# A change to a kernel

A Trainium2 kernel in Tile. Each change is traced through the code before it is run; then its result is given, and at the end why.

## The inputs

From the reference program:

~~~python
D_MODEL = 1024
BATCH = 1
SEQ = 512
DEPTH = 2
GRID_W = 64
CTX_LEN = 256
HEAD_DIM = 64
SCALE = HEAD_DIM ** -0.5
ROPE_HALF = HEAD_DIM // 2
ROPE_FREQS = HEAD_DIM // 4
ROPE_THETA = 10000.0
Q_BLOCK = 128
A_HEADS = 8
A_KV_HEADS = 2
B_HEADS = 8
B_KV_HEADS = 2
WINDOW = 128
C_HEADS = 8
NA_ROWS = 8
NA_COLS = 16
D_HEADS = 8
DECAY_LORA = 64
ICLR_LORA = 64
GATE_LORA = 128
GN_EPS = 64e-5
RMS_EPS = 1e-6
NEG_INF = -1e30
FFN_HIDDEN = -(-8 * D_MODEL // (3 * 256)) * 256
A_Q = A_HEADS * HEAD_DIM
A_KV = A_KV_HEADS * HEAD_DIM
B_Q = B_HEADS * HEAD_DIM
B_KV = B_KV_HEADS * HEAD_DIM
C_W = C_HEADS * HEAD_DIM
D_W = D_HEADS * HEAD_DIM
EVEN_WIDTHS = (A_Q, A_KV, A_KV, B_Q, B_KV, B_KV)
EVEN_IN = A_Q + 2 * A_KV + B_Q + 2 * B_KV
EVEN_MIX = A_Q + B_Q
D_SHIFT_W = 3 * D_W + DECAY_LORA + ICLR_LORA + GATE_LORA
ODD_IN = 3 * C_W + D_SHIFT_W
ODD_MIX = C_W + D_W
N_EVEN = (DEPTH + 1) // 2
N_ODD = DEPTH // 2
_first_inputs = first_inputs
_narrow_inputs = first_inputs
N_MOD = 6
def setup_inputs(seed=0):
    out = dict(first_inputs(seed))
    for name, value in second_inputs(seed + 1).items():
        if name != "x":
            out[name + "_2"] = value
    return out
def setup_inputs(seed=0):
    import zlib
    import numpy as np
    out = dict(_drawn_inputs(seed))
    spreads = {}
    factors = {'rpb_c': 3.354, 'ln_x_b': 2.758, 'norm_g_2': 3.632, 'ssd_conv_b_2': 7.589, 'ssd_d_2': 8.0}
    for name, (base, spread) in spreads.items():
        noise = np.random.default_rng([zlib.crc32(name.encode()), seed]).standard_normal(out[name].shape)
        drawn = base * np.exp(spread * noise) if base else spread * noise
        out[name] = jnp.asarray(drawn.astype(out[name].dtype))
    for name, factor in factors.items():
        out[name] = (out[name] * factor).astype(out[name].dtype)
    return out
~~~

## The kernel

This version passes the check below. Parts that the changes do not touch are left out, as marked.

~~~python
from contextlib import ExitStack
import numpy as np
import concourse.bacc as bacc
import concourse.bass as bass
import concourse.tile as tile
from concourse import bass_utils, mybir
F32 = mybir.dt.float32
F32R = mybir.dt.float32r
AF = mybir.ActivationFunctionType
ALU = mybir.AluOpType
AX = mybir.AxisListType
PSUM = bass.MemoryType.PSUM
P = 128
D = 1024
# ... lines 15 to 25 left out
def _cols(v):
    return np.ascontiguousarray(np.asarray(v, np.float32).reshape(-1, P).T)
def _fm(x):
    t, d = x.shape
    return np.ascontiguousarray(x.T.reshape(d // P, P, t).transpose(1, 0, 2))
def _wt(w, n=P):
    k, m = w.shape
    return np.ascontiguousarray(w.reshape(k // P, P, m // n, n).transpose(2, 1, 0, 3))
def _rows(w):
    return np.ascontiguousarray(w.T.reshape(-1, P, w.shape[0]))
def _consts():
# ... lines 37 to 39 left out
    c["ones"] = np.full((P, P), 1.0 / D)
# ... lines 41 to 77 left out
    t = np.arange(64)[:, None]
    s = np.arange(64)[None, :]
    res = []
    for d in range(2):
        ms = []
        for l in range(6):
            b = 1 << l
            m = (t // b % 2 == 1) & (s // b == t // b - 1)
            m = m if d == 0 else m.T
            if l:
                m = np.pad(m.T.reshape(64, -1, 2, b)[:, :, 1 - d].reshape(64, 32), ((0, 0), (0, 32)))
            ms.append(m)
        ms.append(t < s if d == 0 else t > s)
        ms.append(t <= s if d == 0 else t >= s)
        res.append(np.concatenate([np.tile(m, (2, 1)) for m in ms], axis=1))
    return np.asarray(res, np.float32)
def _na_bias(rpb):
    q = np.arange(P)
    k = np.arange(384)
    res = []
    for q0, k0, n in ((0, 0, 256), (16, 0, 384), (48, 32, 256)):
        c, r = (q0 + q // 8)[:, None], (q % 8)[:, None]
        kc, kr = (k0 + k[:n] // 8)[None, :], (k[:n] % 8)[None, :]
        st = np.clip(c - 8, 0, 48)
        ok = (kc >= st) & (kc < st + 16)
        g = rpb[:, kr - r + 7, np.where(ok, kc - c + 15, 0)]
        res.append(np.where(ok[None], g, np.float32(BIG)))
    return np.ascontiguousarray(np.concatenate(res, axis=2))
def _concat(d):
    off, at = {}, 0
    for k, v in d.items():
        off[k] = (at, v.shape[1])
        at += v.shape[1]
    return off, np.ascontiguousarray(np.concatenate(list(d.values()), axis=1))
def _even_order():
    qa, ka, va, qb, kb, vb = 0, 512, 640, 768, 1280, 1408
    return np.concatenate([np.arange(s, s + n) for s, n in
                           ((ka, 128), (kb, 128), (qa, 512), (qb, 512), (va, 128), (vb, 128))])
def _ffn_in(w):
    n = w.shape[1] // 2
    g, u = _wt(w[:, :n]), _wt(w[:, n:])
    return np.ascontiguousarray(np.stack([g, u], axis=1))
def pack(i):
    a = {k: np.asarray(v, np.float32) for k, v in i.items()}
    d, v = {}, {}
# ... lines 123 to 132 stand in the diff
        d[f"wfi_1_{l}"] = _ffn_in(a["w_ffn_in"][l])
        d[f"wfo_1_{l}"] = _wt(a["w_ffn_out"][l])
    v["gout_1"] = _cols(a["norm_out"])
    w = a["w_in_even"][0][:, _even_order()]
    d["we_in"] = _wt(w)
    d["rope"] = _rope()
    d["we_out"] = _wt(a["w_out_even"][0])
    v["qg"] = np.tile(a["q_norm_a"][0], 2)[:, None]
    v["kg"] = np.tile(a["k_norm_a"][0], 2)[:, None]
    v["sink"] = np.tile(a["sink_b"][0][None, :], (P, 1))
    w = a["w_in_odd"][0]
    d["wo_in"] = _wt(w)
    d["wo_out"] = _wt(np.concatenate([a["w_out_odd"][0, :512], a["w_out_odd"][0, 512:][_turned()]]))
    d["nabias"] = _na_bias(a["rpb_c"][0])
    d["rmask"] = _rwkv_masks()
    v["mu"] = _cols(a["shift_mu"][0])
    lora = np.zeros((P, 2, 2, 512), np.float32)
    lora[:64, :, 0] = a["decay_w2"][0].transpose(1, 0, 2)
    lora[64, :, 0] = a["decay_w0"][0]
    lora[:64, :, 1] = a["iclr_a2"][0].transpose(1, 0, 2)
    lora[64, :, 1] = a["iclr_a0"][0]
    d["lora"] = lora
    d["g2"] = np.ascontiguousarray(a["gate_g2"][0][:, _turned()])
    v["k_k"] = _cols(a["k_k"][0])
    v["k_a"] = _cols(a["k_a"][0])
    v["r_k"] = _cols(a["r_k"][0].reshape(-1))
    v["lnw"] = _cols(a["ln_x_w"][0][_turned()])
    v["lnb"] = _cols(a["ln_x_b"][0][_turned()])
    d["c2T"] = _fm(a["ctx_2"][0])
    for l in range(2):
        d[f"wmod_2_{l}"] = _rows(a["mod_w_2"][l])
        d[f"bmod_2_{l}"] = _cols(a["mod_b_2"][l])
        v[f"gmix_2_{l}"] = _cols(a["norm_g_2"][l, 0])
        v[f"gffn_2_{l}"] = _cols(a["norm_g_2"][l, 1])
        d[f"wfi_2_{l}"] = _ffn_in(a["ffn_w_in_2"][l])
        d[f"wfo_2_{l}"] = _wt(a["ffn_w_out_2"][l])
    v["gout_2"] = _cols(a["final_norm_g_2"])
    w = a["ab_w_in_2"][0]
    k_, v_, lr_, q_, r_, u_, g_ = np.split(w, [256, 768, 800, 1056, 1568, 2080], axis=1)
    lr_ = np.pad(lr_, ((0, 0), (0, 96)))
    d["wa_in"] = _wt(np.concatenate([g_, u_, k_, q_, v_, r_, lr_], axis=1))
    d["wa_out"] = _wt(a["ab_w_out_2"][0])
    gate = np.zeros((P, 2, 256), np.float32)
    gate[0:16, 0] = a["ab_gate_w_2"][0, 0]
    gate[16:32, 1] = a["ab_gate_w_2"][0, 1]
# ... lines 178 to 182 left out
    d["spw"] = np.ascontiguousarray(a["ab_spatial_w_2"][0].transpose(2, 0, 1))
    w = a["ssd_w_in_2"][0]
    w = np.concatenate([w[:, :3136], np.zeros((D, 64), np.float32), w[:, 3136:]], axis=1)
    d["ws_in"] = _wt(w)
    d["ws_out"] = _wt(a["ssd_w_out_2"][0])
    vs = {}
    vs["cw"] = np.concatenate([_cols(a["ssd_conv_w_2"][0, j]) for j in range(5)], axis=1)
    vs["cb"] = _cols(a["ssd_conv_b_2"][0])
# ... lines 191 to 201 left out
def run(steps):
    for _ in steps:
        pass
def chain(products):
    after = iter(())
# ... lines 207 to 214 left out
def weave(base, other, per=1):
# ... lines 216 to 224 left out
class Prog:
    def pool(self, es, name, bufs, side="left", **k):
        return es.enter_context(self.tc.tile_pool(name=name, bufs=bufs, side=side, reuse_waits="tile", **k))
    def __init__(self, tc, aps, off, es):
# ... lines 229 to 236 left out
        self.fill_q, self.weight_engine = [], nc.vector
# ... lines 238 to 247 left out
    def v(self, name):
        return self.at[name]
# ... lines 250 to 270 left out
    def load_w(self, dr, kt, n=P, split=1, wp=None):
# ... lines 272 to 274 left out
        nc.sync.dma_start(out=w if split == 1 else w.rearrange("p (m k) n -> p m k n", m=split), in_=dr)
# ... lines 276 to 290 left out
    def dense(self, dr, kt, act, segs):
        hi, lo = self.load_w(dr, kt)
        return self.dense_w((lambda k: hi[:, k, :], lambda k: lo[:, k, :]), kt, act, segs)
    def dense_pair(self, drs, kt, act, segss, wide=False, by_seg=False):
        ah, al = act
        ws = [dr if isinstance(dr, tuple) else self.load_w(dr, kt) for dr in drs]
        if wide:
            outs = [[t[:, 0:n] if i == 0 else t[:, 512:512 + n] for i, (_, n) in enumerate(segs)]
                    for segs, t in ((segs, self.bank2()) for segs in segss)]
        else:
            outs = [[self.bank(n) for _, n in segs] for segs in segss]
# ... lines 302 to 309 left out
                    yield
        return outs, steps()
    def last_pair(self, drs, kt, act, segs, mod, i_g):
        base = min(t for t, _ in segs) // TX * TX
        outs, st = self.dense_pair(drs, kt, act, [[(t - base, n) for t, n in segs]] * 2, by_seg=True)
        for i, seg in enumerate(segs):
            for k in range(kt):
                next(st)
                if i and k == kt // 2:
                    self.norm_early(segs[i - 1])
            for j in range(2):
                self.residual(KD - 2 + j, (seg,), (outs[j][i],), mod, i_g, True)
        self.norm_early(segs[-1])
    def dense_steps(self, dr, kt, act, segs, done):
        if isinstance(dr, tuple):
            whi, wlo = dr
        else:
            whi, wlo = self.load_w(dr, kt)
            yield
        ah, al = act
        outs = [self.bank(n) for _, n in segs]
        for k in range(kt):
            for w, x, s, e in ((whi, ah, k == 0, False), (whi, al, False, False), (wlo, ah, False, k == kt - 1)):
                for o, (t0, n) in zip(outs, segs):
                    self.nc.tensor.matmul(o, w[:, k], x[:, k, t0:t0 + n], start=s, stop=e)
            if k < kt - 1:
                yield
        yield done(outs)
    def plan_steps(self, gens, units, total):
        steps = chain(gens)
        def pump(i):
            for _ in range(total * (i + 1) // units - total * i // units):
                next(steps, None)
        return pump, lambda: run(steps)
    def dense_w(self, w, kt, act, segs):
        ah, al = act
        outs = [self.bank(n) for _, n in segs]
        acts = [((lambda k, t0=t0, n=n: ah[:, k, t0:t0 + n]), (lambda k, t0=t0, n=n: al[:, k, t0:t0 + n]))
                for t0, n in segs]
        self.mm3(outs, w, acts, kt)
        return outs
    def mod_start(self, pool):
        nc = self.nc
        cv = self.v("c_1").rearrange("p (k i) -> p k i", i=2)
        st = pool.tile([P, KD, 32], F32, name="st_1")
# ... lines 355 to 387 stand in the diff
        bm = self.v("bmod_1_0")
        def step(n, bufs=None):
            ps = self.bank_t() if bufs is None else self.bank()
            for kk in range(2):
                if bufs is None:
                    w = self.wk.tile([P, 4, 256], F32, tag="wmod", name="wmod")
                    nc.sync.dma_start(out=w, in_=dr[n][:, 4 * kk:4 * kk + 4])
                else:
                    w = bufs[kk]
                for g in range(4):
                    nc.tensor.matmul(ps[32 * g:32 * g + 32, 0:256], st[:, 4 * kk + g, :], w[:, g, :],
                                     start=kk == 0, stop=kk == 1)
            e = self.wk.tile([P, TX], F32, tag="sq", name="mode", bufs=3)[:, 0:256] if bufs is None else bufs[2]
            nc.scalar.copy(e, ps[:, 0:256])
            pt = self.bank_t()
            for j in range(2):
                nc.tensor.transpose(pt[:, 128 * j:128 * j + 128], e[:, 128 * j:128 * j + 128], self.c("ident"))
            o = out[:, 2 * n:2 * n + 2, :]
            nc.vector.tensor_reduce(out=o, in_=pt[:, 0:256].rearrange("p (j g r) -> p j r g", j=2, g=4)[:, :, 0:2, :],
# ... lines 407 to 413 stand in the diff
    def gain(self, name, mod, i0, out=None, at=slice(0, KD)):
        g = out if out is not None else self.big.tile([P, KD, 2], F32, tag="gains", name=f"gs_{name}", bufs=2)
        self.nc.vector.scalar_tensor_tensor(out=g[:, at], in0=mod[:, i0:i0 + 8][:, at], scalar=1.0,
                                            in1=self.v(name)[:, at].unsqueeze(2).to_broadcast([P, at.stop - at.start, 2]),
                                            op0=ALU.add, op1=ALU.mult)
        return g
    def lnexp(self):
        self.tc.keep_in_program_order(self.nc.scalar.preload_act_table_set("natural_log_exp_and_others"))
    def sum_squares(self, seg, scratch):
        nc = self.nc
        t0, n = seg
        acc = self.acc[:, t0:t0 + n]
        for k in range(KD):
            sq = scratch()[:, :n] if k else acc
            nc.scalar.activation(out=sq, in_=self.xs(k, seg), func=AF.Square)
            if k:
                nc.vector.tensor_tensor(out=acc, in0=acc, in1=sq, op=ALU.add)
        self.summed.add(t0)
    def rstd(self, seg, out=None):
        nc = self.nc
        if seg[0] in self.normed:
            return self.acc[:, seg[0]:seg[0] + seg[1]]
        t0, n = seg
        if t0 not in self.summed:
            self.sum_squares(seg, lambda: self.wk.tile([P, TX], F32, tag="sq", name="sq", bufs=3))
        self.summed.remove(t0)
        ps = self.bank(n)
        nc.tensor.matmul(ps, self.c("ones"), self.acc[:, t0:t0 + n], start=True, stop=True)
        return self.rsqrt(ps, n, out)
    def rsqrt_fine(self, ps, n):
        nc = self.nc
        r = self.rsqrt(ps, n)
        t = self.wk.tile([P, TX], F32, tag="sq", name="nw", bufs=3)[:, :n]
        nc.vector.scalar_tensor_tensor(out=t, in0=ps, scalar=self.c("eps"), in1=r, op0=ALU.add, op1=ALU.mult)
        nc.vector.scalar_tensor_tensor(out=t, in0=t, scalar=-0.5, in1=r, op0=ALU.mult, op1=ALU.mult)
        nc.vector.scalar_tensor_tensor(out=r, in0=t, scalar=1.5, in1=r, op0=ALU.add, op1=ALU.mult)
        return r
    def rsqrt(self, ps, n, out=None):
        nc = self.nc
        r = self.wk.tile([P, TX], F32, tag="rs", name="rs")[:, :n] if out is None else out
        nc.scalar.activation(out=r, in_=ps, func=AF.Ln, bias=self.c("eps"))
        nc.scalar.activation(out=r, in_=r, func=AF.Exp, scale=-0.5)
        return r
    def norm_steps(self, hi, lo, segs, gs, mod, i_sh, cm=False, rstd=None, by_seg=True):
        base = min(t for t, _ in segs) // TX * TX
        if any(t0 not in self.summed | self.normed for t0, _ in segs):
# ... lines 460 to 501 left out
    def residual(self, m, segs, pss, mod, i_g, sums=False):
# ... lines 503 to 509 left out
    def squares(self, m, segs, pss):
# ... lines 511 to 516 left out
        if self.fold:
            todo.append((self.fold[0], self.fold[1][:, m:m + 1], [self.bank(n) for _, n in segs]))
# ... lines 519 to 523 left out
        if m:
            for acc, _, pss in todo:
# ... lines 526 to 532 left out
    def folded(self, gs):
# ... lines 534 to 540 left out
        def rstd(seg):
# ... lines 542 to 545 left out
            ps = [self.bank(n) for _ in range(2)]
            for p, z in zip(ps, (self.acc, acc)):
                nc.tensor.matmul(p, self.c("ones"), z[:, t0:t0 + n], start=True, stop=True)
            la, w = (self.wk.tile([P, TX], F32, tag="rs", name="rs")[:, :n] for _ in range(2))
# ... lines 550 to 565 left out
    def ffn(self, blk, l, mod, gs, segs, first, last, ahead=None):
        nc = self.nc
        loc = [(t0 - segs[0][0], n) for t0, n in segs]
        nt = sum(n for _, n in segs)
        wi, wo = self.a[f"wfi_{blk}_{l}"], self.a[f"wfo_{blk}_{l}"]
        with ExitStack() as es:
# ... lines 572 to 585 left out
            (pg, pu), st = self.dense_pair(pair, KD, (hi, lo), (first, first), by_seg=True)
            run(self.norm_steps(hi, lo, first, gs, mod, 24))
            if self.fold:
                self.sum_squares(SEG_C, lambda: gp.tile([P, TX], F32, tag="g", name="sq"))
            if ahead:
                self.fill_q = self.mod_dots(*ahead, hp)
            j0 = 0
            for nj in (8, 7, 7):
                ah = hp.tile([P, 8, nt], F32R, tag="ah", name="ah")
                al = hp.tile([P, 8, nt], F32R, tag="al", name="al")
                for j in range(nj):
# ... lines 597 to 601 left out
                    for (t0, n), g_, u_ in zip(loc if j0 + j else first, pg, pu):
# ... lines 603 to 606 left out
                    self.fill((j0 + j) % 4 != 3)
                ends = j0 + nj == 22
                for m in range(KD - 2 * ends):
                    po = self.dense(wo[m][:, j0:j0 + nj], nj, (ah, al), loc)
                    self.residual(m, segs, po, mod, 40, ends)
                    if nj == 8 or m < 4:
                        self.fill(m % 2)
# ... lines 614 to 616 left out
            assert not self.fill_q
# ... lines 618 to 673 left out
            for i, (mo, m) in enumerate(mk):
                nc.tensor.matmul(S[:, mo:mo + P], idr, m, start=False, stop=i == len(mk) - 1)
    def softmax(self, S, n, pool, scale, sink=None):
        nc = self.nc
        st = pool.tile([P, 4], F32, tag="st", name="st", bufs=8)
        m, nm, l, e = (st[:, i:i + 1] for i in range(4))
        nc.vector.tensor_reduce(out=m, in_=S, op=ALU.max, axis=AX.X)
        if sink is None:
            nc.vector.tensor_scalar(out=nm, in0=m, scalar1=-scale, scalar2=None, op0=ALU.mult)
        else:
            nc.vector.tensor_scalar(out=nm, in0=m, scalar1=-scale, scalar2=sink[1], op0=ALU.mult, op1=ALU.min)
            nc.scalar.activation(out=e, in_=sink[0], func=AF.Exp, bias=nm)
        p = pool.tile([P, T], F32, tag="p", name="p", bufs=3)[:, :n]
        nc.scalar.activation(out=p, in_=S, func=AF.Exp, bias=nm, scale=scale, accum_out=l)
        if sink is not None:
            nc.vector.tensor_tensor(out=l, in0=l, in1=e, op=ALU.add)
        nc.vector.reciprocal(out=l, in_=l)
        nc.gpsimd.tensor_scalar(out=p, in0=p, scalar1=l, scalar2=1.0, op0=ALU.mult, op1=ALU.mult)
        return p
    def attend(self, units, keys, first, third, pool, background, n=12):
        nu = len(units)
        pend, pts = [], []
        pump = flush = None
        for i in range(nu + 3):
            if i < nu and i % n == 0:
                if flush:
                    flush()
                pump, flush = background(i)
            if i < nu:
                pend.append((units[i], first(units[i])))
            v = i - 2
            if 0 <= v < nu:
                u, p = pend.pop(0)
                pt, halves = self.transpose_p(p, keys(u) * P, pool, v)
                next(halves)
                if i < nu:
                    pump(i % n)
                for _ in halves:
                    pass
            w = i - 3
            if w >= 0 and w % 2 == 1:
                third(units[w], pts[:2])
                del pts[:2]
            if 0 <= v < nu:
                pts.append(pt)
# ... lines 719 to 725 stand in the diff
        return pt, self.transpose_steps(p, kt, pt, eng)
    def transpose_steps(self, p, kt, pt, eng):
        nc = self.nc
        for i, k0 in enumerate(range(0, kt, 3)):
            ps = self.bank_t()
            w = min(3, kt - k0)
            for k in range(w):
                nc.tensor.transpose(ps[:, k * P:k * P + P], p[:, (k0 + k) * P:(k0 + k + 1) * P], self.c("ident"))
            src = ps[:, :w * P].rearrange("p (k q) -> p k q", q=P)
            if (eng + i) % 2 == 0:
                nc.scalar.copy(pt[:, k0:k0 + w], src)
            else:
                nc.vector.tensor_copy(pt[:, k0:k0 + w], src)
            yield
    def pv(self, y, pts, vs, kt):
        nc = self.nc
        for k in range(kt):
            for h in range(2):
                nc.tensor.matmul(y[64 * h:64 * h + 64, :], vs[h](k), pts[h][:, k, :], start=k == 0, stop=k == kt - 1)
    def even(self, mod, gs, begin):
        nc, a = self.nc, self.a
        segs = (SEG_X, SEG_C)
        with ExitStack() as es:
            pool = lambda name, bufs: self.pool(es, name, bufs)
            e2 = ExitStack()
            self.psum(e2, mm=2, s2=2, tp=1)
            psy = self.pool(e2, "psy", 1, space=PSUM)
            self.sbuf(es)
            ep = pool("even", 1)
            hi = ep.tile([P, KD, T], F32R, name="ehi")
            lo = ep.tile([P, KD, T], F32R, name="elo")
            wm = ep.tile([P, 3, 2, 4, 256], F32, tag="ey", name="wm")
            vt = ep.tile([P, 6, 256], F32, name="evt")
            win = a["we_in"]
            e3 = ExitStack()
            mp = self.pool(e3, "evenm", 1)
            wm2 = mp.tile([P, 3, 2, 4, 256], F32, name="wm2")
            es_ = [mp.tile([P, 256], F32, name=f"mode{i}") for i in range(2)]
            bufs = [[w[:, i, 0], w[:, i, 1], e] for i in range(3) for w, e in zip((wm, wm2), es_)]
            start, load = begin(ep, bufs)
            (pk, pq), st = self.dense_pair((win[0], win[2]), KD, (hi, lo), (segs, segs), wide=True)
            for i in range(2, 6):
                load(i)
            self.load_c("c_even", ep)
            self.rope_t = ep.tile([P, 2, TX], F32, name="rope")
# ... lines 771 to 825 left out
            def first(u):
# ... lines 827 to 834 left out
            def third(u, pts):
                att, qt, half, b, h = u
                kt, _, _ = plan(att, half, b)
                yp = psy.tile([P, P], F32, tag="y", name="y")
                vo = 128 * att + 64 * (qt // 2)
                self.pv(yp, pts, [lambda k: vt[:, kt[k], vo:vo + 64]] * 2, len(kt))
                nc.scalar.copy(y[:, 4 * att + qt, half * TX + b * P:half * TX + b * P + P], yp)
            units = [(att, qt, half, b, h) for att in range(2) for qt in range(4)
                     for half, b in ((0, 0), (1, 0), (0, 1), (0, 2), (1, 1), (0, 3)) for h in range(2)]
            for seg in segs[::-1]:
                self.sum_squares(seg, lambda: self.wk.tile([P, TX], F32, tag="sq", name="sq", bufs=3))
            self.lnexp()
            start(0)
            norm = self.norm_steps(hi, lo, segs[::-1], gs, mod, 0, by_seg=False)
            next(norm)
            for j in range(4):
                if j < 3:
                    start(j + 1)
                for _ in range(2):
                    next(norm)
                    next(st)
            run(norm)
            run(st)
            e3.close()
            qp = pool("evenq", 2)
            y = ep.tile([P, KD, T], F32, tag="ey", name="ey")
            weave(chain(steps_v(hf) for hf in range(2)), (x for y in (done_k(0, pk), done_q(0, 0, pq)) for x in y))
            keys = lambda u: len(plan(*u[:1], *u[2:4])[0])
            out, last = {}, []
            def parts(n):
                for i, nm in enumerate(("yh", "yl")):
                    out[i] = ep.tile([P, KD, T], F32R, tag=("ehi", "elo")[i], name=nm)
                for k in range(n):
                    part(k)
                    yield
            def part(k):
                for t0, n in segs:
                    self.split(out[0][:, k, t0:t0 + n], out[1][:, k, t0:t0 + n], y[:, k, t0:t0 + n])
            def out0():
                def done(po):
                    self.residual(0, segs, po, mod, 16, True)
                    yield
                yield from self.dense_steps(a["we_out"][0], KD, (out[0], out[1]), segs, done)
            def background(i):
                qi = i // 12 + 1
                if qi == 8:
                    last[:] = self.plan_steps([parts(KD - 1), out0()], 12, 2 * KD - 1)
                    return last
                gens = [steps_q(qi // 4, qi % 4)]
# ... lines 884 to 889 stand in the diff
            last[1]()
            yh, yl = out[0], out[1]
            e2.close()
            self.psum(es, mm=8)
            for m in range(1, KD - 2):
                self.residual(m, segs, self.dense(a["we_out"][m], KD, (yh, yl), segs), mod, 16, True)
            self.last_pair([a["we_out"][m] for m in (6, 7)], KD, (yh, yl), segs, mod, 16)
    def odd(self, mod, gs):
        nc, a = self.nc, self.a
        with ExitStack() as outer:
            dp = self.pool(outer, "oddd", 1, space=bass.MemoryType.DRAM)
            R = dict(y=self.x[TX].rearrange("p k t -> p (k t)").rearrange("p (g t) -> p g t", g=4))
            with ExitStack() as es:
                self.sbuf(es, "right")
                hp = self.pool(es, "oddh", 1, "right")
                hi = hp.tile([P, KD, T], F32R, name="ohi")
                lo = hp.tile([P, KD, T], F32R, name="olo")
                with ExitStack() as e2:
                    self.psum(e2, mm=2, s2=2, tp=1)
                    psy = self.pool(e2, "psy", 1, space=PSUM)
                    norm = self.norm_steps(hi, lo, (SEG_X, SEG_C), gs, mod, 0)
                    with ExitStack() as e3:
                        yc = self.pool(e3, "oddc", 1).tile([P, 4, TX], F32, name="yc")
                        self.neighbourhood(yc, hi, lo, psy, norm)
                        R["yc"] = dp.tile([P, 4, TX], F32, name="ycd")
                        nc.sync.dma_start(out=R["yc"], in_=yc)
                yp = self.pool(outer, "oddy", 1)
                inner = ExitStack()
                op = self.pool(inner, "odd", 1)
                wp = self.pool(inner, "wpo", 2)
                t = lambda shape, name: op.tile([P] + shape, F32, name=name)
                R.update(ru=t([T], "ru"), ra=t([T], "ra"), lora=t([2, 2, 512], "lora"), mk=t([2, 8, 64], "rmask"))
                nc.sync.dma_start(out=R["lora"], in_=a["lora"])
                nc.sync.dma_start(out=R["mk"], in_=a["rmask"].rearrange("d p (m q) -> p d m q", q=64))
                self.load_c("c_odd", op)
                for nm, shape in (("bo", [P, 4, TX]), ("gt", [P, 4, TX]), ("r", [P, 4, TX]), ("v", [P, 4, TX]), ("k", [P, 4, T]), ("kap", [P, 4, T]), ("vtok", [T, 512])):
                    R[nm] = dp.tile(shape, F32, name=f"{nm}_d")
                with ExitStack() as e2:
                    self.psum(e2, mm=6, tp=2)
                    parts = lambda: [yp.tile([P, 4, TX], F32R, tag=t, name=t) for t in ("yh", "yl")]
                    more = self.others(R, parts(), wp, mod)
                    self.rwkv_inputs(R, hi, lo, more)
                    self.fill(len(self.fill_q))
            self.wes.close()
            self.wp = wp
            self.rwkv(R, mod, inner, parts, more)
    def neighbourhood(self, yc, hi, lo, psy, norm):
        nc, a = self.nc, self.a
        win = a["wo_in"]
        with ExitStack() as es:
# ... lines 940 to 983 left out
            def first(u):
# ... lines 985 to 996 left out
            def third(u, pts):
                p, m, h = u
                kt, _ = plan(m)
# ... lines 1000 to 1015 left out
            self.attend(units, lambda u: len(plan(u[1])[0]), first, third, qp, background, 8)
# ... lines 1017 to 1023 left out
    def rwkv_inputs(self, R, hi, lo, more):
        nc, a = self.nc, self.a
        both = (SEG_X, SEG_C)
        with ExitStack() as es:
# ... lines 1028 to 1065 left out
            def gate(po):
# ... lines 1067 to 1069 left out
                for p in range(4):
                    for d in range(2):
# ... lines 1072 to 1075 left out
                        if d == 0:
                            first = t
                        else:
                            nc.vector.tensor_tensor(out=qs[:, p], in0=first, in1=t, op=ALU.add)
# ... lines 1080 to 1156 left out
            steps[10:10] = [(None for _ in zip(range(4), more))]
            steps[13:13] = [(None for _ in zip(range(2), more))]
            run(chain(steps))
    def rwkv(self, R, mod, inner, parts, more):
        nc, a = self.nc, self.a
        DEC = float(np.exp(-0.5))
        with ExitStack() as es:
# ... lines 1164 to 1176 left out
            def prod(ps, lam, mu, *terms, base=0, step=64, at=0, n=64):
                lb, mb = LAY[lam][0], LAY[mu][0]
                bits = [0, 0, 0]
                for bits[3 - lb - mb] in range(2):
                    for i, (L, Rb) in enumerate(terms):
                        for bits[lb] in range(2):
                            for bits[mb] in range(2):
                                g = 2 * bits[LAY[lam][1]] + bits[LAY[lam][2]]
                                h = HALF[bits[lb]]
                                o0 = base + step * bits[3 - lb - mb] + at
                                nc.tensor.matmul(ps[HALF[bits[mb]], bits[lb], o0:o0 + n], L(g)[h], Rb(g)[h],
                                                 start=i == 0, stop=i == len(terms) - 1)
            def seen(ps, lam, mu, base=0, step=64, at=0, n=64):
                v = ps[:, :, base:base + 2 * step].rearrange("p b (s w) -> p b s w", s=2)[:, :, :, at:at + n]
# ... lines 1191 to 1261 left out
            def unit(d, i):
# ... lines 1263 to 1282 left out
                prod(ps, "N", "T", (kd, ev), step=P, n=nn)
                B = sm("B", 6, nn)
                nc.vector.tensor_tensor(out=two(B), in0=seen(ps, "N", "T", step=P, n=nn), in1=mask(d, 6, nn // 64), op=ALU.mult)
# ... lines 1286 to 1304 left out
                for l in range(1, 6):
                    blk = lambda t_: t_.rearrange("p (n two b) -> p n two b", two=2, b=1 << l)[:, :, 1 - d]
# ... lines 1307 to 1309 left out
                    prod(ps, "J", "N", (grp(A), (lambda g: blk(X[:, g]))), base=256, step=32, n=32)
# ... lines 1311 to 1313 left out
                    nc.vector.tensor_tensor(out=two(w), in0=seen(ps, "J", "N", base=256, step=32, n=32), in1=m, op=ALU.mult)
                    yield
                    ps = pair()
                    prod(ps, "N", "J", (grp(xt), grp(w)), step=32, n=32)
                    xb = X.rearrange("p (x y) (n two b) -> p x y n two b", x=2, two=2, b=1 << l)[:, :, :, :, 1 - d]
                    s = seen(ps, "N", "J", step=32, n=32).rearrange("p x y (n b) -> p x y n b", b=1 << l)
# ... lines 1320 to 1358 left out
            def readout(cols, yh, yl):
                of = lambda t_: t_.rearrange("p g (n t) -> p g n t", t=64)[:, :, cols]
                bo, gt, rs, sq = big("kx"), big("kk"), big("em", 1), big("av", 1)
                for t_, nm in ((bo, "bo"), (gt, "gt")):
                    for n in range(2):
                        c0 = 64 * (cols.start + n * cols.step)
                        nc.sync.dma_start(out=t_[:, :, n], in_=R[nm][:, :, c0:c0 + 64])
                yield
                pc, pv = (self.bank().rearrange("p (g n t) -> p g n t", g=4, n=2) for _ in range(2))
# ... lines 1368 to 1403 left out
            while start or live:
                live += [f(*at) for f, *at in start.pop(tick, ())]
                live = [u for u in live if next(u, start) is not start]
                if tick < 15:
                    for _ in range(3):
# ... lines 1409 to 1437 left out
    def out_half(self, name, k0, act, segs, mod, sums=False, m0=0, m1=KD):
# ... lines 1439 to 1456 left out
    def ab(self, mod, gs):
        nc, a = self.nc, self.a
        segs = (SEG_X, SEG_C)
        with ExitStack() as es:
# ... lines 1461 to 1465 left out
            with ExitStack() as e2:
# ... lines 1467 to 1481 left out
                def gelu(dst, po, order=lambda ins: None):
                    for o, (t0, n) in zip(po, segs):
                        order(nc.scalar.activation(out=dst[:, t0:t0 + n], in_=o, func=AF.Gelu_apprx_tanh))
# ... lines 1485 to 1497 left out
                with ExitStack() as e3:
# ... lines 1499 to 1506 left out
                    def values(h):
                        def done(po):
# ... lines 1509 to 1511 left out
                            for _ in range(3):
# ... lines 1513 to 1521 left out
                    def norm_v():
                        st = mp.tile([P, 6, 6], F32, name="bst")
                        mv = mp.tile([P, 6, 2], F32, name="bmv")
                        for i in range(6):
# ... lines 1526 to 1531 left out
                            for _ in range(4):
# ... lines 1533 to 1584 left out
    def gla_tools(self, G, U, es):
# ... lines 1586 to 1643 left out
        order = {0: [8, 9, 10, 11] + list(range(8)), 1: [11, 10, 9, 8] + list(range(7, -1, -1))}
        S = {}
        def states(j):
            for d in range(2):
                c, nx = order[d][j], order[d][j + 1]
# ... lines 1649 to 1663 left out
        def group(i0, p):
            tp = pools["t"]
            chunks = [(i, e) for i in range(2) for e in range(2)]
            parts = []
            for h in range(2):
                k = slice(64 * h, 64 * h + 64)
                ps = self.bank_t()[:, 0:256].rearrange("p (d i l) -> p d i l", d=2, i=2)
                for d in range(2):
                    u = U[d, p]
                    for i, e in chunks:
# ... lines 1674 to 1747 left out
    def ssd_dt(self, n, ps, tmp, pool, Z):
# ... lines 1749 to 1782 left out
        for nm, m0, m1 in (("dtw", "su", "sl"), ("ed", "ones", "ones"), ("ac", "tu", "tl")):
# ... lines 1784 to 1791 left out
            else:
                nc.scalar.activation(out=Z[nm], in_=src, func=AF.Exp, scale=float(D) if nm == "ed" else 1.0)
# ... lines 1794 to 1802 left out
    def ssd_conv(self, j, ps, n, pool, bufs, dst):
# ... lines 1804 to 1809 left out
        nc.scalar.activation(out=acc, in_=ps, func=AF.Identity, scale=w(2), bias=self.v("cb")[:, j:j + 1])
# ... lines 1811 to 1815 left out
    def ssd_part(self, n, hi, lo, sp, R):
# ... lines 1817 to 1834 left out
        def prep(g, r):
            def feature(nm, j):
                def done(ps):
# ... lines 1838 to 1840 left out
                    if nm == "B":
                        for _ in range(6):
# ... lines 1843 to 1846 left out
            def inner(i):
                def done(ps):
# ... lines 1849 to 1854 left out
                    for _ in range(7):
# ... lines 1856 to 1877 left out
    def ssd(self, mod, gs):
        nc, a = self.nc, self.a
        zbuf = self.x[TX].rearrange("p k t -> p (k t)").rearrange("p (i t) -> p i t", i=4)
        with ExitStack() as es:
# ... lines 1882 to 1887 left out
            for nm in ("cw", "cb"):
# ... lines 1889 to 1905 left out
    def ssd_context(self, hi, lo, states, sp, es, other, R):
# ... lines 1907 to 1911 left out
        rs = [{} for _ in range(4)]
# ... lines 1913 to 1930 left out
    def ssd_tokens(self, hi, lo, states, acd, zbuf, mod, es):
# ... lines 1932 to 1940 left out
        rs = [{} for _ in range(4)]
# ... lines 1942 to 1953 left out
        def outs(g, r):
            def late(m):
# ... lines 1956 to 1966 left out
            return [late(m) for m in range(0, KD, 2)]
        def tail(g, r, t0, n):
# ... lines 1969 to 1983 left out
            nc.scalar.activation(out=q, in_=ps, func=AF.Ln, scale=float(D // 512), bias=self.c("eps"))
# ... lines 1985 to 1995 left out
        def math(g, r, before, first):
# ... lines 1997 to 2004 left out
            cb = []
            for d, m in ((0, "tu"), (1, "tl")):
                t_ = tl(f"cb{d}", [nk, P], 1)
                nc.vector.tensor_tensor(out=t_, in0=ps.rearrange("p (c t) -> p c t", c=nk),
                                        in1=self.c(m).unsqueeze(1).to_broadcast([P, nk, P]), op=ALU.mult)
                cb.append(t_)
            units = [(c if d == 0 else nk - 1 - c, d) for c in range(nk) for d in range(2)]
            loaded, made = {}, {}
            def load(u):
                c, d = u
                rb = tl("rb", [8, P], 3)
                j0 = 32 * d + 8 * g
                nc.sync.dma_start(out=rb, in_=acd[c, j0:j0 + 8].rearrange("j t -> (j t)").partition_broadcast(P))
                loaded[u] = rb
            def elementwise(u):
                c, d = u
                rb = loaded.pop(u)
# ... lines 2022 to 2027 left out
                nc.vector.tensor_tensor(out=rb, in0=rb, in1=cb[d][:, c].unsqueeze(1).to_broadcast([P, 8, P]), op=ALU.mult)
# ... lines 2029 to 2036 left out
            load(units[0])
            load(units[1])
# ... lines 2039 to 2041 left out
            for i, u in enumerate(units):
                c, d = u
                if i + 2 < len(units):
                    load(units[i + 2])
# ... lines 2046 to 2050 left out
                for _ in range(3):
# ... lines 2052 to 2059 left out
                                             start=w is x, stop=w is not x)
                    if q == 1:
                        yield
                if more:
                    S2 = tl(f"S{d}", [512], 2)
                    state(r, c, old, S2, psum, xw)
                    S[d] = S2
                yield
                yy = r["y"][:, :, c * P:c * P + P]
                nc.vector.tensor_tensor(out=yy, in0=yy, in1=y, op=ALU.add)
                if g == 3 and i >= 5:
                    if i == 5:
                        run(first)
                    yield from tail(g, r, *((P, 2 * P), (3 * P, P), (0, P))[i - 5])
                yield
        before = iter(())
        for g in range(4):
            todo = outs(g - 1, rs[g - 1]) if g else []
            first = chain(zs(g) + todo[:1 if g == 3 else 4])
            bg = (x for b in (first, chain(prep(g + 1, rs[g + 1]) if g < 3 else ())) for x in b)
            weave(bg, math(g, rs[g], before, first), 2 if g < 3 else 1)
            before = tail(g, rs[g], 0, n)
        run(chain(todo[1:] + outs(3, rs[3])))
        self.norm_early(SEG_X)
def program(tc, aps, off, parts=("L0", "L1", "M0", "M1")):
    nc = tc.nc
    with ExitStack() as es:
        K = Prog(tc, aps, off, es)
        nc.sync.dma_start(out=K.x[TX], in_=aps["cT"])
        if "L0" not in parts:
            nc.sync.dma_start(out=K.x[0], in_=aps["xT"])
        mods = {}
        K.weights("right")
        K.fes = ExitStack()
        def ahead(blk, l):
            mods[blk, l] = K.big.tile([P, 48, 2], F32, tag="mod", name=f"mod_{blk}_{l}", bufs=2)
            return blk, l, mods[blk, l]
        def gains(blk, l):
            if (blk, l) not in mods:
                with ExitStack() as e2:
                    K.sbuf(e2)
                    K.fill_q = K.mod_dots(*ahead(blk, l), K.pool(e2, "dots", 1))
                    K.fill(24)
            mod = mods[blk, l]
            return mod, K.gain(f"gmix_{blk}_{l}", mod, 8), lambda: K.gain(f"gffn_{blk}_{l}", mod, 32)
        if "L0" in parts:
# ... lines 2106 to 2115 stand in the diff
                            nc.sync.dma_start(out=bufs[i % 6][kk], in_=aps["wmod_1_0"][order[i]][:, 4 * kk:4 * kk + 4])
                load(0)
                load(1)
                for k in range(0, KD, 2):
                    nc.sync.dma_start(out=K.x[0][:, k:k + 2], in_=aps["xT"][:, k:k + 2])
                def start(j):
                    for i in (2 * j, 2 * j + 1):
                        first[i](bufs[i % 6])
                        load(i + 6)
                    K.gain("gmix_1_0", mod, 8, g1, slice(2 * j, 2 * j + 2))
                return start, load
            K.even(mod, g1, begin)
            g2 = lambda: K.gain("gffn_1_0", mod, 32)
            K.ffn(1, 0, mod, g2(), (SEG_X, SEG_C), (SEG_X, SEG_C), (SEG_X, SEG_C), ahead(1, 1) if "L1" in parts else None)
        if "L1" in parts or "O" in parts:
            mod, g1, g2 = gains(1, 1)
            K.odd(mod, g1)
            if "O" not in parts:
                if "M0" in parts:
                    nc.sync.dma_start(out=K.x[TX], in_=aps["c2T"])
                if "M0" in parts:
                    fold = K.pool(K.fes, "fold", 1, "right")
                    K.fold = fold.tile([P, TX], F32, name="fold"), K.v("gout_1")
                K.ffn(1, 1, mod, g2(), (SEG_X,), HALVES, HALVES, ahead(2, 0) if "M0" in parts else None)
        if "M0" in parts or "A" in parts:
            if "L1" not in parts:
                nc.sync.dma_start(out=K.x[TX], in_=aps["c2T"])
            mod, g1, g2 = gains(2, 0)
            K.ab(mod, g1)
            K.fes.close()
            if "A" not in parts:
                K.ffn(2, 0, mod, g2(), (SEG_X, SEG_C), (SEG_X, SEG_C), (SEG_C, SEG_X), ahead(2, 1) if "M1" in parts else None)
        if "M1" in parts or "S" in parts:
            mod, g1, g2 = gains(2, 1)
            K.ssd(mod, g1)
            if "S" not in parts:
                K.ffn(2, 1, mod, g2(), (SEG_X,), HALVES, HALVES)
                K.final("gout_2", aps["outT"])
        if "M1" not in parts:
            nc.sync.dma_start(out=aps["outT"], in_=K.x[0])
        if "outC" in aps:
            nc.sync.dma_start(out=aps["outC"], in_=K.x[TX])
        K.wes.close()
def kernel(**inputs):
    arrays, off = pack(inputs)
    nc = bacc.Bacc("TRN2", target_bir_lowering=False, num_devices=1)
    aps = {n: nc.dram_tensor(n, v.shape, F32, kind="ExternalInput").ap() for n, v in arrays.items()}
    aps["outT"] = nc.dram_tensor("outT", [P, KD, TX], F32, kind="ExternalOutput").ap()
# ... lines 2164 to 2168 left out
    return np.ascontiguousarray(o.transpose(2, 1, 0).reshape(1, TX, D))
~~~

## The check

Each version is built for the chip and then run in the instruction-level simulator with its race detector on. The run must end, and the outputs must be finite and agree with the reference within bounds. A version can fail by a data race, a semaphore race, a deadlock, NaN or inf, wrong values, a read of memory that it has not written, or a refusal by the build. The simulator fills memory that was never written with NaN and refuses most reads of bytes that still belong to an earlier tile. Tile gives a tile its slot at its first write; tiles of one tag take their slots in the order in which the code first writes them, while other ready work may be reordered; a deadlock over slots is found when the kernel is built.

## Change 1, to the kernel above

~~~diff
--- before.py
+++ after.py
@@ -123,10 +123,11 @@
     d["xT"] = _fm(a["x"][0])
     d["cT"] = _fm(a["ctx"][0])
     v["c_1"] = np.stack([_cols(a["c"][0]), _cols(a["c_ctx"])], axis=2).reshape(P, 16)
+    d["wmodr_1_0"] = np.ascontiguousarray(_rows(a["w_mod"][0])[16:])
     d["cv_1"] = np.stack([a["c"][0], a["c_ctx"]])
     d["cv_2"] = np.stack([a["c_2"][0], a["c_ctx_2"]])
     for l in range(2):
-        d[f"wmod_1_{l}"] = _wt(a["w_mod"][l], 256) if l == 0 else _rows(a["w_mod"][l])
+        d[f"wmod_1_{l}"] = np.ascontiguousarray(_wt(a["w_mod"][l], 256)[:8]) if l == 0 else _rows(a["w_mod"][l])
         (d if l else v)[f"bmod_1_{l}"] = _cols(a["b_mod"][l])
         v[f"gmix_1_{l}"] = _cols(a["norm_mix"][l])
         v[f"gffn_1_{l}"] = _cols(a["norm_ffn"][l])
@@ -355,33 +356,36 @@
         nc.vector.memset(st, 0.0)
         nc.scalar.activation(out=st[:, :, 0:2], in_=cv, func=AF.Silu)
         return st
-    def mod_dots(self, blk, l, out, pool):
-        nc = self.nc
-        dr = self.a[f"wmod_{blk}_{l}"]
-        bm = pool.tile([P, 48], F32, name="bm")
-        nc.sync.dma_start(out=bm, in_=self.a[f"bmod_{blk}_{l}"])
-        cb = pool.tile([P, 2, D], F32, name="cb")
-        nc.sync.dma_start(out=cb, in_=self.a[f"cv_{blk}"].rearrange("i d -> (i d)").partition_broadcast(P))
+    def mod_dots(self, blk, l, out, pool, first=0, own=None):
+        nc = self.nc
+        dr = self.a[f"wmod_{blk}_{l}" if l or blk == 2 else "wmodr_1_0"]
+        if first:
+            bm = self.v(f"bmod_{blk}_{l}")
+        else:
+            bm = pool.tile([P, 48], F32, name="bm")
+            nc.sync.dma_start(out=bm, in_=self.a[f"bmod_{blk}_{l}"])
+        cb = own[0] if own else pool.tile([P, 2, D], F32, name="cb")
+        nc.sync.dma_start(out=cb, in_=self.a[f"cv_{blk}"].partition_broadcast(P))
         loaded = {}
         def load(j):
             if j < 48:
                 loaded[j] = self.wk.tile([P, D], F32, tag="wmod", name="wmod")
-                nc.sync.dma_start(out=loaded[j], in_=dr[j])
+                nc.sync.dma_start(out=loaded[j], in_=dr[j - 2 * first])
         def step(n):
-            if n == 0:
-                load(0)
+            if n == first:
+                load(2 * first)
                 self.tc.keep_in_program_order(nc.scalar.activation(out=cb, in_=cb, func=AF.Silu))
             for j in (2 * n, 2 * n + 1):
                 load(j + 1)
                 w = loaded.pop(j)
                 for i in range(2):
-                    t = pool.tile([P, D], F32, tag="wdot", name="wdot")
+                    t = own[1] if own else pool.tile([P, D], F32, tag="wdot", name="wdot")
                     dot = nc.vector.scalar_tensor_tensor(out=t, in0=w, scalar=1.0, in1=cb[:, i], op0=ALU.mult, op1=ALU.mult,
                                                          accum_out=out[:, j, i:i + 1])
                     self.tc.keep_in_program_order(dot)
             o = out[:, 2 * n:2 * n + 2, :]
             nc.vector.tensor_tensor(out=o, in0=o, in1=bm[:, 2 * n:2 * n + 2].unsqueeze(2).to_broadcast([P, 2, 2]), op=ALU.add)
-        return [lambda n=n: step(n) for n in range(24)]
+        return [lambda n=n: step(n) for n in range(first, 24)]
     def mod_chunks(self, st, out):
         nc = self.nc
         dr = self.a["wmod_1_0"]
@@ -407,7 +411,7 @@
                                     op=ALU.add, axis=AX.X)
             nc.vector.tensor_tensor(out=o, in0=o, in1=bm[:, 2 * n:2 * n + 2].unsqueeze(2).to_broadcast([P, 2, 2]),
                                     op=ALU.add)
-        return [lambda *b, n=n: step(n, *b) for n in range(24)]
+        return [lambda *b, n=n: step(n, *b) for n in range(8)]
     def fill(self, n):
         for _ in range(min(n, len(self.fill_q))):
             self.fill_q.pop(0)()
@@ -719,7 +723,7 @@
             if v < 0:
                 pump(i % n)
             if i % 4 == 3:
-                self.fill(1)
+                self.fill(1 + (len(self.fill_q) > 4))
     def transpose_p(self, p, n, pool, eng):
         kt = n // P
         pt = pool.tile([P, 6, P], F32, tag="pt", name="pt", bufs=3)[:, :kt]
@@ -884,6 +888,8 @@
                 if qi == 3:
                     gens.append(steps_k(1))
                 return self.plan_steps(gens, 12, 12 * len(gens))
+            late = y[:, 4:8].rearrange("p k t -> p (k t)")
+            self.fill_q = self.mod_dots(1, 0, mod, None, 8, (late[:, 0:2 * D].rearrange("p (i d) -> p i d", i=2), late[:, 2 * D:3 * D]))
             self.attend(units, keys, first, third, qp, background)
             self.fill(len(self.fill_q))
             part(KD - 1)
@@ -2106,10 +2112,9 @@
             mod = K.big.tile([P, 48, 2], F32, tag="mod", name="mod_1_0", bufs=2)
             g1 = K.big.tile([P, KD, 2], F32, tag="gains", name="gs_first", bufs=2)
             def begin(pool, bufs):
-                K.fill_q = K.mod_chunks(K.mod_start(pool), mod)
+                chunks = K.mod_chunks(K.mod_start(pool), mod)
                 order = [j + 4 * i for j in range(4) for i in range(2)]
-                first = [K.fill_q[n] for n in order]
-                del K.fill_q[:8]
+                first = [chunks[n] for n in order]
                 def load(i):
                     if i < len(order):
                         for kk in range(2):
~~~

### Trace

1. The hunks, in order.
 - `pack`: new DRAM array `wmodr_1_0`, rows 16 onward of `_rows(a["w_mod"][0])`; `wmod_1_0` is cut to its first 8 chunks.
 - `mod_dots`: new `first` and `own`; changes the source name, `bm`, `cb`, the row index `j - 2 * first`, the broadcast form of `cv_`, the scratch `t` and the returned range.
 - `mod_chunks`: returns 8 steps, not 24.
 - `attend`: `self.fill(1 + (len(self.fill_q) > 4))`.
 - `even`: `late` is a view of `y[:, 4:8]` (tag `ey`), and `fill_q` is set from `mod_dots(1, 0, mod, None, 8, ...)`.
 - `begin`: the chunks stay local; `fill_q` no longer receives them.

2. Array shapes. `_rows` gives `w.T.reshape(-1, P, 1024)`. `N_MOD` is 6, so the width is 6144 and there are 48 rows of [128, 1024]; `[16:]` leaves 32. `_wt(w, 256)` gives 24 chunks [P, 8, 256]; `[:8]` covers columns 0 to 2047, that is mod columns 0 to 15. Does anything still ask for chunk 8 or above? `order = [j + 4 * i for j in range(4) for i in range(2)]` is 0,4,1,5,2,6,3,7, and `load` indexes `aps["wmod_1_0"][order[i]]` only under `i < len(order)`. The maximum is 7, and `first = [chunks[n] for n in order]` needs indices 0 to 7 of a list of 8. Both fit.

3. Name selection. `f"wmod_{blk}_{l}" if l or blk == 2 else "wmodr_1_0"`: (1,1) gives `wmod_1_1`, (2,0) `wmod_2_0`, (2,1) `wmod_2_1`, (1,0) `wmodr_1_0`. `aps` is built from every packed array, so the new name exists. The callers in `ffn` and `gains` pass four positional arguments, so `first=0` and `own=None` keep the old row index and tiles there.

4. The loop with first=8. Step n=8 runs `load(16)`, reading `dr[0]`, which is original row 16; then j=16 loads 17 and pops 16, j=17 loads 18. A middle step n=15 takes j=30 (`dr[14]`) and 31. The last, n=23, takes j=46 (loads 47, `dr[31]`) and j=47, where `load(48)` does nothing. Every pop has its load, and the top index 31 is the last of 32.

5. Does the dot give the same values as the matmul form? `dr[j-16][p, d]` is w[d, 128j+p]; `cb[:, i]` is Silu of row i of `cv_1`, stacked [c, c_ctx], the order `c_1` uses. The accumulator goes to `out[:, j, i:i+1]`. `bm = self.v("bmod_1_0")` is the `_cols` array, [P, 48], already read by `mod_chunks`; it is indexed `2n:2n+2` with n in 8..23, so 16 to 47. Since `first` is 8, `pool` is None but never touched; `own` avoids the other two `pool.tile` calls. The bias is added once per chunk, so columns 16 to 47 agree up to fp32 rounding.

6. The broadcast DMA. Source `cv_1` is [2, 1024]; `partition_broadcast(P)` without the flattening puts a leading zero-step dim, giving [128, 2, 1024] by its name, and the destination `cb` is [P, 2, D]. Only flattened uses appear elsewhere, so acceptance of a 2-D source is not shown by the printed lines. A repeated source is allowed by the Trainium skill's DMA page, and the destination names each element once. The shapes match on paper; a small doubt about the builder stays.

7. The borrowed space. T is 768 (TX 512 plus 256 context), so `y[:, 4:8]` flattens to 4*768 = 3072 floats, exactly 3*D. `late[:, 0:2D]` is `cb`, `late[:, 2D:3D]` is `wdot`. They are disjoint, with no overrun and nothing newly allocated.

8. Does `y` own its slot by then? `y` has tag `ey`, shared with `wm` (3*2*4*256 = 6144 floats, equal to 8*768), and its first write is now the `cb` DMA instead of the first `third` copy. That DMA must wait for the last reader of `wm`, a matmul in `start(j)`. All `start` calls are traced before `e3.close()`, and the loads behind them, up to `load(7)`, are traced earlier too. So the new DMA waits on work that needs nothing behind it. The order within the tag is still `wm`, then `y`; no cycle forms.

9. Do the attention outputs for att=1 overwrite `cb` before the dots end? `fill_q` has 16 entries. `attend` fills at i = 3, 7, 11, 15, 19, 23, two each, giving 14, 12, 10, 8, 6, 4. Then one each at i = 27, 31, 35, 39: empty at 39. `units` holds 4*6*2 = 48 with att=0 first; `third` runs at odd w = i-3, so the first att=1 pair is w=49, at i=52. Its copy writes `y[:, 4 + qt, ...]`. Every dot is therefore traced before that write, and Tile orders a later write after earlier readers and writers of one tile.

10. Could scratch remain in what `part` splits? Columns 4 to 7 receive all four `qt` and six (half, b) blocks: 0..3 of TX and 0..1 of the context, 768 columns. `pv` fills both 64-partition halves of `yp`. All of `late` is replaced before `split`; in `background` the parts start at qi == 8, i = 84.

11. Are mod columns 16 and up ready for readers? `g1` uses columns 8 to 15 and the norm's shift starts at column 0, both from the eight chunks through `start`. The gate at 16 is first read by `residual(0, ..., 16, True)` inside `out0`, traced from i = 84 on. The `gffn_1_0` gain at 32 comes after `even`. All follow i = 39.

12. The tag `wmod` in `self.wk`: [P, D] is 4096 bytes per partition, as [P, 4, 256] was. `load(j + 1)` precedes the pop of j, so two are live, the pattern `ffn` also needs; the `wk` buffer count is unseen. With one buffer, `load(j + 1)` would wait on a dot traced after it, while that dot reads data already loaded, so the reader could still run and free the slot. This closes without needing the count.

13. Engine neighbours. The dot is a VectorE instruction with SBUF operands `w` and `cb`, both from partition 0: the same quadrant, so the cross-quadrant hang in the Trainium skill's VectorE page does not arise. `t` is rewritten by the same engine and never read; that rewrite, like the add reading `out` after the accumulator, is a tracked dependency. The in-place Silu on `cb` follows its DMA and precedes the dots by the same tracking.

14. Silu now sits amid softmax `Exp` after `lnexp()` preloaded one set. Would the next `Exp` meet the wrong table? The Trainium skill's ScalarE page says a back-end pass puts a load before every activation that needs one. That costs time, not values.

15. Leftovers. `attend` in `odd` uses the new fill count too, but `assert not self.fill_q` ends the preceding `ffn`, so the queue starts empty there. In `even`, `self.fill(len(self.fill_q))` follows `attend`. Between `begin` and `attend` the queue is empty, and `fill` on an empty list does nothing. Lines 771 to 825 are left out; nothing printed there touches `y`.

16. Weighing. No fault followed from any step. The riskiest access is the use of `y[:, 4:8]` as `cb` and scratch; the two-per-visit fill, empty at i = 39 against the first att=1 write at i = 52, closes it. Remaining doubts are the unflattened broadcast and the unseen lines. The forecast is that the version passes.

Verdict before the run: it passes the check (chance of passing: 87 in 100).

### Result

The version passed the check.

## Why change 1 passed

A near version was refused by the build:

~~~text
ValueError: Not enough space for pool "evend" with 12 kb per partition, max_allocated=0 in MemoryType.SB. There was 2.375 kb per partition left
  Pool allocated at kernel.py:228
  line 2169, in kernel: program(tc, aps, off)
  line 2091, in program: with ExitStack() as es:
~~~

From that version to this one:

~~~diff
--- before.py
+++ after.py
@@ -357,5 +357,5 @@
         nc.scalar.activation(out=st[:, :, 0:2], in_=cv, func=AF.Silu)
         return st
-    def mod_dots(self, blk, l, out, pool, first=0):
+    def mod_dots(self, blk, l, out, pool, first=0, own=None):
         nc = self.nc
         dr = self.a[f"wmod_{blk}_{l}" if l or blk == 2 else "wmodr_1_0"]
@@ -365,6 +365,6 @@
             bm = pool.tile([P, 48], F32, name="bm")
             nc.sync.dma_start(out=bm, in_=self.a[f"bmod_{blk}_{l}"])
-        cb = pool.tile([P, 2, D], F32, name="cb")
-        nc.sync.dma_start(out=cb, in_=self.a[f"cv_{blk}"].rearrange("i d -> (i d)").partition_broadcast(P))
+        cb = own[0] if own else pool.tile([P, 2, D], F32, name="cb")
+        nc.sync.dma_start(out=cb, in_=self.a[f"cv_{blk}"].partition_broadcast(P))
         loaded = {}
         def load(j):
@@ -380,5 +380,5 @@
                 w = loaded.pop(j)
                 for i in range(2):
-                    t = pool.tile([P, D], F32, tag="wdot", name="wdot")
+                    t = own[1] if own else pool.tile([P, D], F32, tag="wdot", name="wdot")
                     dot = nc.vector.scalar_tensor_tensor(out=t, in0=w, scalar=1.0, in1=cb[:, i], op0=ALU.mult, op1=ALU.mult,
                                                          accum_out=out[:, j, i:i + 1])
@@ -724,5 +724,5 @@
                 pump(i % n)
             if i % 4 == 3:
-                self.fill(1)
+                self.fill(1 + (len(self.fill_q) > 4))
     def transpose_p(self, p, n, pool, eng):
         kt = n // P
@@ -889,5 +889,6 @@
                     gens.append(steps_k(1))
                 return self.plan_steps(gens, 12, 12 * len(gens))
-            self.fill_q = self.mod_dots(1, 0, mod, pool("evend", 1), 8)
+            late = y[:, 4:8].rearrange("p k t -> p (k t)")
+            self.fill_q = self.mod_dots(1, 0, mod, None, 8, (late[:, 0:2 * D].rearrange("p (i d) -> p i d", i=2), late[:, 2 * D:3 * D]))
             self.attend(units, keys, first, third, qp, background)
             self.fill(len(self.fill_q))
~~~

The easiest place to break was the scratch of the moved dots: `cb` is [P, 2, D] F32, 8 KiB per partition, and `wdot` another 4 KiB, needed while `even` holds its own tiles. The near version took them from `pool("evend", 1)`, and the build refused it: "evend" needs 12 kb, 2.375 kb were left. This version passes `None` and lends `y[:, 4:8]`, 4 × 768 = 3072 floats, exactly 3 × D or 12 KiB, so no pool is opened.

The loan is sound because `y[:, 4 * att + qt, ...]` reaches columns 4 to 7 only with att = 1, whose first pair (units 48 and 49) is copied at w = 49, i = 52. The queue holds 16 steps; `self.fill(1 + (len(self.fill_q) > 4))` at i = 3, 7, ... takes two six times and one four times, so it is empty at i = 39. Under the old `self.fill(1)` the sixteenth step would fall at i = 63, after that copy, and later dots would read attention output as `cb` (not run). Tile orders conflicting accesses to one tile in the order in which the code traces them, so the code's own order decides the values. Each column of `late` is fully overwritten before its own `part(k)`: the last copy into column 6 is at i = 86 and `part(6)` is pumped at i = 89, and the last copy into column 7 is at i = 98 and `part(KD - 1)` follows `attend`.

On a chip. No chip run of this version is shown, and a pass in the simulator leaves that open.

The trace in hindsight. The forecast was right. Steps 7 and 9 decide it: the exact 3072-float fit, and the queue empty at i = 39 before the write at i = 52. Step 9's counts hold when recounted: 14, 12, 10, 8, 6, 4, then 3, 2, 1, 0. Step 10 is loose: the parts start at i = 84, when columns 6 and 7 are not yet complete (their last copies are at i = 86 and i = 98), so not all of `late` is replaced before the splitting starts; its conclusion holds only column by column. Step 6 left open whether the builder takes the unflattened `cv_` broadcast; the pass settles that it does, with the right values. Step 12 left the buffer count of `wk` unseen, and step 15 rested on the left-out lines of `even`; the pass shows neither caused a failure in this check. The trace did not name what the loan saves, the 12 KiB pool that could not be placed.

To carry over. When a change borrows part of a later output tile as scratch, check that its size fits exactly and count the trips to show that the last scratch use is traced before the first real write to those columns.
